# Start-up instruction patterns added to the constants stage: strided and narrow matmuls, and wide elementwise operations on scratch tiles

A Trainium2 kernel in Tile, reviewed for correctness before it was run.

## The reference

~~~python
import math
import jax, jax.numpy as jnp
from jax import lax
import numpy as np
D_MODEL = 1024
BATCH = 1
SEQ = 512
DEPTH = 2
CHUNK = 64
MEM_LEN = 256
Q_BLOCK = 128
RMS_EPS = 1e-6
NEG_INF = -1e30
FOX_HEAD_DIM = 64
FOX_HEADS = (D_MODEL // 2) // FOX_HEAD_DIM
DIFF_QK_DIM = 64
DIFF_V_DIM = 2 * DIFF_QK_DIM
DIFF_HEADS = (D_MODEL // 2) // DIFF_V_DIM
ATTN_IN_WIDTH = 3 * FOX_HEADS * FOX_HEAD_DIM + FOX_HEADS + DIFF_HEADS * (4 * DIFF_QK_DIM + DIFF_V_DIM)
MLSTM_HEADS = 4
MLSTM_V_DIM = D_MODEL // MLSTM_HEADS
MLSTM_QK_DIM = MLSTM_V_DIM // 2
MLSTM_CONV = 4
MLSTM_IN_WIDTH = 2 * MLSTM_HEADS * MLSTM_QK_DIM + 2 * MLSTM_HEADS * MLSTM_V_DIM + 2 * MLSTM_HEADS
XATTN_HEADS = 4
XATTN_HEAD_DIM = D_MODEL // XATTN_HEADS
D_FF = 256 * math.ceil(8 * D_MODEL / 3 / 256)
FFN_CONV = 3
N_EVEN = (DEPTH + 1) // 2
N_ODD = DEPTH // 2
kernel_name = "fox_diff_mlstm_convffn_hybrid"
def rms_norm(x, gain):
    x32 = x.astype(jnp.float32)
    y = x32 * lax.rsqrt(jnp.mean(x32 * x32, axis=-1, keepdims=True) + RMS_EPS)
    return (y * gain.astype(jnp.float32)).astype(x.dtype)
def causal_depthwise_conv(x, w):
    K = w.shape[0]
    S = x.shape[1]
    xp = jnp.pad(x, ((0, 0), (K - 1, 0), (0, 0)))
    y = xp[:, 0:S, :] * w[0]
    for tap in range(1, K):
        y = y + xp[:, tap:tap + S, :] * w[tap]
    return y
def split_heads(t, n_heads):
    B, S, _ = t.shape
    return t.reshape(B, S, n_heads, -1).transpose(0, 2, 1, 3)
def merge_heads(t):
    B, H, S, d = t.shape
    return t.transpose(0, 2, 1, 3).reshape(B, S, H * d)
def to_blocks(t, size):
    B, H, S = t.shape[:3]
    return jnp.moveaxis(t.reshape(B, H, S // size, size, *t.shape[3:]), 2, 0)
def from_blocks(t):
    nb, B, H, size = t.shape[:4]
    return jnp.moveaxis(t, 0, 2).reshape(B, H, nb * size, *t.shape[4:])
def forgetting_attention(q, k, v, log_f):
    S = q.shape[2]
    scale = q.shape[-1] ** -0.5
    F = jnp.cumsum(log_f, axis=-1)
    k_pos = jnp.arange(S)
    starts = jnp.arange(S // Q_BLOCK) * Q_BLOCK
    def block(args):
        start, q_b, F_b = args
        q_pos = start + jnp.arange(Q_BLOCK)
        logits = jnp.einsum('bhqd,bhkd->bhqk', q_b, k, preferred_element_type=jnp.float32) * scale
        logits = logits + F_b[..., :, None] - F[..., None, :]
        logits = jnp.where(k_pos[None, :] <= q_pos[:, None], logits, NEG_INF)
        p = jax.nn.softmax(logits, axis=-1)
        return jnp.einsum('bhqk,bhkd->bhqd', p.astype(v.dtype), v)
    out = lax.map(block, (starts, to_blocks(q, Q_BLOCK), to_blocks(F, Q_BLOCK)))
    return from_blocks(out)
def differential_attention(q1, q2, k1, k2, v, lam):
    S = q1.shape[2]
    scale = q1.shape[-1] ** -0.5
    k_chunk = jnp.arange(S) // CHUNK
    starts = jnp.arange(S // Q_BLOCK) * Q_BLOCK
    def block(args):
        start, q1_b, q2_b = args
        q_chunk = (start + jnp.arange(Q_BLOCK)) // CHUNK
        mask = k_chunk[None, :] <= q_chunk[:, None]
        l1 = jnp.einsum('bhqd,bhkd->bhqk', q1_b, k1, preferred_element_type=jnp.float32) * scale
        l2 = jnp.einsum('bhqd,bhkd->bhqk', q2_b, k2, preferred_element_type=jnp.float32) * scale
        p1 = jax.nn.softmax(jnp.where(mask, l1, NEG_INF), axis=-1)
        p2 = jax.nn.softmax(jnp.where(mask, l2, NEG_INF), axis=-1)
        p = p1 - lam * p2
        return jnp.einsum('bhqk,bhkd->bhqd', p.astype(v.dtype), v)
    out = lax.map(block, (starts, to_blocks(q1, Q_BLOCK), to_blocks(q2, Q_BLOCK)))
    return from_blocks(out)
def fox_diff_mixer(xn, w_in, fox_bf, lq1, lk1, lq2, lk2, subln, w_out, lambda_init):
    B, S, _ = xn.shape
    proj = xn @ w_in
    fw = FOX_HEADS * FOX_HEAD_DIM
    dqk = DIFF_HEADS * 2 * DIFF_QK_DIM
    cuts = np.cumsum([fw, fw, fw, FOX_HEADS, dqk, dqk]).tolist()
    fq, fk, fv, ff, dq, dk, dv = jnp.split(proj, cuts, axis=-1)
    log_f = jax.nn.log_sigmoid((ff + fox_bf).astype(jnp.float32)).transpose(0, 2, 1)
    fox_out = forgetting_attention(split_heads(fq, FOX_HEADS), split_heads(fk, FOX_HEADS),
                                   split_heads(fv, FOX_HEADS), log_f)
    dq = dq.reshape(B, S, DIFF_HEADS, 2, DIFF_QK_DIM).transpose(0, 2, 3, 1, 4)
    dk = dk.reshape(B, S, DIFF_HEADS, 2, DIFF_QK_DIM).transpose(0, 2, 3, 1, 4)
    lam = (jnp.exp(jnp.sum(lq1.astype(jnp.float32) * lk1.astype(jnp.float32)))
           - jnp.exp(jnp.sum(lq2.astype(jnp.float32) * lk2.astype(jnp.float32))) + lambda_init)
    d_out = differential_attention(dq[:, :, 0], dq[:, :, 1], dk[:, :, 0], dk[:, :, 1],
                                   split_heads(dv, DIFF_HEADS), lam)
    d_out = rms_norm(d_out, subln) * (1.0 - lambda_init)
    mixed = jnp.concatenate([merge_heads(fox_out), merge_heads(d_out)], axis=-1)
    return mixed @ w_out
def mlstm_chunkwise(q, k, v, i_pre, log_f):
    B, H, _, dqk = q.shape
    dv = v.shape[-1]
    causal = jnp.tril(jnp.ones((CHUNK, CHUNK), dtype=bool))
    def step(carry, xs):
        C, n, m = carry
        qc, kc, vc, ic, fc = xs
        b = jnp.cumsum(fc, axis=-1)
        g = b[..., -1]
        D = jnp.where(causal, b[..., :, None] - b[..., None, :] + ic[..., None, :], NEG_INF)
        inter = b + m[..., None]
        m_t = jnp.maximum(inter, jnp.max(D, axis=-1))
        w_inter = jnp.exp(inter - m_t)
        W = jnp.exp(D - m_t[..., None])
        qk = jnp.einsum('bhtd,bhsd->bhts', qc, kc) * W
        num = w_inter[..., None] * jnp.einsum('bhtd,bhde->bhte', qc, C) + jnp.einsum('bhts,bhse->bhte', qk, vc)
        den = w_inter * jnp.einsum('bhtd,bhd->bht', qc, n) + jnp.sum(qk, axis=-1)
        h = num / jnp.maximum(jnp.abs(den), jnp.exp(-m_t))[..., None]
        a = g[..., None] - b + ic
        m_new = jnp.maximum(g + m, jnp.max(a, axis=-1))
        decay = jnp.exp(g + m - m_new)
        wk = jnp.exp(a - m_new[..., None])
        C_new = decay[..., None, None] * C + jnp.einsum('bhs,bhsd,bhse->bhde', wk, kc, vc)
        n_new = decay[..., None] * n + jnp.einsum('bhs,bhsd->bhd', wk, kc)
        return (C_new, n_new, m_new), h
    init = (jnp.zeros((B, H, dqk, dv), jnp.float32), jnp.zeros((B, H, dqk), jnp.float32),
            jnp.zeros((B, H), jnp.float32))
    xs = (to_blocks(q, CHUNK), to_blocks(k, CHUNK), to_blocks(v, CHUNK),
          to_blocks(i_pre, CHUNK), to_blocks(log_f, CHUNK))
    _, h = lax.scan(step, init, xs)
    return from_blocks(h)
def mlstm_mixer(xn, w_in, conv_qk, b_i, b_f, head_norm, w_out):
    proj = xn @ w_in
    qkw = MLSTM_HEADS * MLSTM_QK_DIM
    vw = MLSTM_HEADS * MLSTM_V_DIM
    cuts = np.cumsum([2 * qkw, vw, MLSTM_HEADS, MLSTM_HEADS]).tolist()
    qk_pre, v, ig, fg, og = jnp.split(proj, cuts, axis=-1)
    qk = jax.nn.silu(causal_depthwise_conv(qk_pre, conv_qk))
    q, k = jnp.split(qk, 2, axis=-1)
    q = split_heads(q, MLSTM_HEADS).astype(jnp.float32) * (MLSTM_QK_DIM ** -0.5)
    k = split_heads(k, MLSTM_HEADS).astype(jnp.float32)
    v = split_heads(v, MLSTM_HEADS).astype(jnp.float32)
    i_pre = (ig + b_i).astype(jnp.float32).transpose(0, 2, 1)
    log_f = jax.nn.log_sigmoid((fg + b_f).astype(jnp.float32)).transpose(0, 2, 1)
    h = mlstm_chunkwise(q, k, v, i_pre, log_f)
    h = rms_norm(h, head_norm.reshape(MLSTM_HEADS, 1, MLSTM_V_DIM))
    h = merge_heads(h).astype(xn.dtype) * jax.nn.sigmoid(og)
    return h @ w_out
def memory_cross_attention(xn, memn, wq, wkv, wo):
    q = split_heads(xn @ wq, XATTN_HEADS)
    k, v = jnp.split(memn @ wkv, 2, axis=-1)
    k = split_heads(k, XATTN_HEADS)
    v = split_heads(v, XATTN_HEADS)
    logits = jnp.einsum('bhqd,bhmd->bhqm', q, k, preferred_element_type=jnp.float32) * (XATTN_HEAD_DIM ** -0.5)
    p = jax.nn.softmax(logits, axis=-1)
    out = jnp.einsum('bhqm,bhmd->bhqd', p.astype(v.dtype), v)
    return merge_heads(out) @ wo
def conv_ffn(xn, w_up, conv_w, conv_b, w_down):
    h = causal_depthwise_conv(xn @ w_up, conv_w) + conv_b
    g, u = jnp.split(h, 2, axis=-1)
    return (jax.nn.gelu(g) * u) @ w_down
def setup_inputs(seed: int = 0) -> dict:
    key = jax.random.key(seed)
    ks = iter(jax.random.split(key, 40))
    def nrm(shape, scale):
        return jax.random.normal(next(ks), shape, jnp.float32) * scale
    def gain(shape):
        return 1.0 + nrm(shape, 0.02)
    out_scale = (2.0 * D_MODEL) ** -0.5
    return {
        'x': nrm((BATCH, SEQ, D_MODEL), 1.0),
        'mem': nrm((BATCH, MEM_LEN, D_MODEL), 1.0),
        'mix_norm': gain((DEPTH, D_MODEL)),
        'xattn_norm': gain((DEPTH, D_MODEL)),
        'mem_norm': gain((DEPTH, D_MODEL)),
        'ffn_norm': gain((DEPTH, D_MODEL)),
        'attn_w_in': nrm((N_EVEN, D_MODEL, ATTN_IN_WIDTH), D_MODEL ** -0.5),
        'attn_fox_bf': jnp.linspace(1.0, 4.0, FOX_HEADS, dtype=jnp.float32) + nrm((N_EVEN, FOX_HEADS), 0.1),
        'diff_lq1': nrm((N_EVEN, DIFF_QK_DIM), 0.1),
        'diff_lk1': nrm((N_EVEN, DIFF_QK_DIM), 0.1),
        'diff_lq2': nrm((N_EVEN, DIFF_QK_DIM), 0.1),
        'diff_lk2': nrm((N_EVEN, DIFF_QK_DIM), 0.1),
        'diff_subln': gain((N_EVEN, DIFF_V_DIM)),
        'attn_w_out': nrm((N_EVEN, D_MODEL, D_MODEL), out_scale),
        'mlstm_w_in': nrm((N_ODD, D_MODEL, MLSTM_IN_WIDTH), D_MODEL ** -0.5),
        'mlstm_conv_qk': nrm((N_ODD, MLSTM_CONV, 2 * MLSTM_HEADS * MLSTM_QK_DIM), MLSTM_CONV ** -0.5),
        'mlstm_b_i': nrm((N_ODD, MLSTM_HEADS), 0.1),
        'mlstm_b_f': jnp.linspace(3.0, 6.0, MLSTM_HEADS, dtype=jnp.float32) + nrm((N_ODD, MLSTM_HEADS), 0.1),
        'mlstm_head_norm': gain((N_ODD, MLSTM_HEADS * MLSTM_V_DIM)),
        'mlstm_w_out': nrm((N_ODD, D_MODEL, D_MODEL), out_scale),
        'xattn_wq': nrm((DEPTH, D_MODEL, D_MODEL), D_MODEL ** -0.5),
        'xattn_wkv': nrm((DEPTH, D_MODEL, 2 * D_MODEL), D_MODEL ** -0.5),
        'xattn_wo': nrm((DEPTH, D_MODEL, D_MODEL), out_scale),
        'ffn_w_up': nrm((DEPTH, D_MODEL, 2 * D_FF), D_MODEL ** -0.5),
        'ffn_conv_w': nrm((DEPTH, FFN_CONV, 2 * D_FF), FFN_CONV ** -0.5),
        'ffn_conv_b': nrm((DEPTH, 2 * D_FF), 0.02),
        'ffn_w_down': nrm((DEPTH, D_FF, D_MODEL), (2.0 * D_FF) ** -0.5),
        'final_norm': gain((D_MODEL,)),
    }
def reference(x, mem, mix_norm, xattn_norm, mem_norm, ffn_norm,
              attn_w_in, attn_fox_bf, diff_lq1, diff_lk1, diff_lq2, diff_lk2, diff_subln, attn_w_out,
              mlstm_w_in, mlstm_conv_qk, mlstm_b_i, mlstm_b_f, mlstm_head_norm, mlstm_w_out,
              xattn_wq, xattn_wkv, xattn_wo,
              ffn_w_up, ffn_conv_w, ffn_conv_b, ffn_w_down, final_norm):
    for layer in range(DEPTH):
        j = layer // 2
        xn = rms_norm(x, mix_norm[layer])
        if layer % 2 == 0:
            lambda_init = 0.8 - 0.6 * math.exp(-0.3 * layer)
            mixed = fox_diff_mixer(xn, attn_w_in[j], attn_fox_bf[j], diff_lq1[j], diff_lk1[j],
                                   diff_lq2[j], diff_lk2[j], diff_subln[j], attn_w_out[j], lambda_init)
        else:
            mixed = mlstm_mixer(xn, mlstm_w_in[j], mlstm_conv_qk[j], mlstm_b_i[j], mlstm_b_f[j],
                                mlstm_head_norm[j], mlstm_w_out[j])
        x = x + mixed
        x = x + memory_cross_attention(rms_norm(x, xattn_norm[layer]), rms_norm(mem, mem_norm[layer]),
                                       xattn_wq[layer], xattn_wkv[layer], xattn_wo[layer])
        x = x + conv_ffn(rms_norm(x, ffn_norm[layer]), ffn_w_up[layer], ffn_conv_w[layer],
                         ffn_conv_b[layer], ffn_w_down[layer])
    return rms_norm(x, final_norm)
_drawn_inputs = setup_inputs
def setup_inputs(seed=0):
    import zlib
    import numpy as np
    out = dict(_drawn_inputs(seed))
    spreads = {}
    factors = {'mix_norm': 2.832,
     'xattn_norm': 8.0,
     'mem_norm': 8.0,
     'ffn_norm': 3.434,
     'diff_lk1': 8.0,
     'diff_lq2': 8.0,
     'diff_subln': 6.288,
     'mlstm_b_i': 64.0,
     'mlstm_head_norm': 8.0,
     'ffn_conv_b': 3.501,
     'final_norm': 9.711}
    for name, (base, spread) in spreads.items():
        noise = np.random.default_rng([zlib.crc32(name.encode()), seed]).standard_normal(out[name].shape)
        drawn = base * np.exp(spread * noise) if base else spread * noise
        out[name] = __import__('jax').numpy.asarray(drawn.astype(out[name].dtype))
    for name, factor in factors.items():
        out[name] = (out[name] * factor).astype(out[name].dtype)
    return out
~~~

## The kernel before

This version passed the check below.

Parts that the change does not touch are left out, as marked.

~~~python
import math
import numpy as np
import concourse.bass as bass
import concourse.tile as tile
from concourse import mybir
from concourse.masks import make_identity
F32 = mybir.dt.float32
F32R = mybir.dt.float32r
I32 = mybir.dt.int32
AF = mybir.ActivationFunctionType
ALU = mybir.AluOpType
AX = mybir.AxisListType
P = 128
SEQ = 512
DM = 1024
KB8 = DM // P
MEM = 256
DFF = 2816
NPAIR = DFF // P
CHUNKS = [(0, 4), (4, 4), (8, 4), (12, 4), (16, 6)]
SEVEN = (range(5, 21), range(5, 22))
EPS = 1e-6
X_AT, X_STEP = 2.6, 0.6
WARM = 12
DECAY_AT = 90.0
MEM_AT, MEM_STEP = (140.0, 90.0), (24.0, 16.0)
FILLS, FILL_AT, FILL_PRIO = 2, (210.0, 140.0), 99
SOFT_PRIO, OGATE_PRIO, V1_PRIO = 5, 18, 31
BIG = 1e30
BANKS = {"s": ("s", 2), "b": ("s", 2), "w": ("w", 2), "t": ("w", 2)}
FOX_Q, FOX_K, FOX_V, FOX_F, DIF_Q, DIF_K, DIF_V = 0, 512, 1024, 1536, 1544, 2056, 2568
VEC = {}
# ... lines 33 to 40 left out
NVEC = _at
def alternate(ap):
    return ap.rearrange("p (r k) -> p k r", r=2)
def banked(ps):
    return ps.rearrange("p (k r) -> p k r", r=2)
def restored(ps):
# ... lines 47 to 49 left out
ORDERED = ("vector", "scalar",)
# ... lines 51 to 117 left out
MM = 0.216
AHEAD = {"SP": 14.0, "POOL": 10.0, "ACT": 5.0, "DVE": 5.0}
# ... lines 120 to 126 left out
class Sched:
# ... lines 128 to 141 left out
    def run(self):
# ... lines 143 to 153 left out
        while any(todo.values()):
            best = None
            for e, ts in todo.items():
                soon, pick = inf, None
                for t in ts[:120]:
                    at = max(t.after, -99.0 if e == "-" else now[e])
                    ok = True
                    for d in t.deps:
                        if d.end is None:
# ... lines 163 to 196 left out
class InOrder:
# ... lines 198 to 201 left out
    def __getattr__(self, name):
        issue = getattr(self.engine, name)
        def call(*a, **k):
            i = issue(*a, **k)
            if self.last is not None and (self.on or self.next):
                self.tc.add_manual_dep(i.ins, self.last, self.info, reason="planned order")
# ... lines 208 to 210 left out
    def follow(self):
        self.next = True
class Engines:
    def __init__(self, tc, names):
# ... lines 215 to 223 left out
class Builder:
# ... lines 225 to 235 left out
    def til(self, pool, tag, shape=(P, 512), dtype=F32, bufs=None):
        return pool.tile(list(shape), dtype, tag=tag, name=self.nm(tag), bufs=bufs or 2)
    def pad(self, pool, n):
        if n:
            pool.tile([P, n // 4], F32, name=self.nm("pad"))
# ... lines 241 to 245 left out
    def weight_tiles(self):
        return [self.til(self.wp, tag, (P, 1024), dtype, bufs=3) for tag, dtype in (("raw", F32), ("wh", F32R), ("wl", F32R))]
    def weight(self, src, cols=1024):
        raw, hi, lo = self.weight_tiles()
        self.nc.sync.dma_start(raw[:, :cols], src)
        self.split(hi[:, :cols], lo[:, :cols], raw[:, :cols])
        return hi, lo
    def sub(self, lo, v, hi):
        self.nc.vector.tensor_tensor(out=lo, in0=v, in1=hi.bitcast(F32), op=ALU.subtract)
    def split(self, hi, lo, v):
        self.nc.scalar.copy(hi, v)
        self.sub(lo, v, hi)
    def mm3(self, out, wh, wl, xh, xl, first, last, parts=False):
        mm = self.nc.tensor.matmul
        out, xh, xl = banked(out), alternate(xh), alternate(xl)
        mm(out, wh, xh, start=first, stop=False, skip_group_check=parts)
        mm(out, wh, xl, start=False, stop=False, skip_group_check=parts)
        mm(out, wl, xh, start=False, stop=last, skip_group_check=parts)
    def proj(self, src, xh, xl, n=SEQ, nk=KB8):
        wh, wl = self.weight(src, nk * P)
        self.turn4 += 1
        ps = self.acc_bank(self.turn4 % 4)
        for k in range(nk):
            s = slice(k * P, (k + 1) * P)
            self.mm3(ps[:, :n], wh[:, s], wl[:, s], xh[k][:, :n], xl[k][:, :n], k == 0, k == nk - 1)
        return ps
    def p_proj(self, pl, src, xs, evac, chain, deps=(), kdeps=None, edeps=(), prio=None, n=SEQ, nk=KB8, order=None, etake=(), per=2, eorder=(), load=()):
# ... lines 273 to 276 left out
        for c, e in zip(cuts, cuts[1:] + [nk]):
            ks = order[c:e]
            def fn(c=c, ks=ks):
                if c == 0:
                    st["w"] = self.weight(src, nk * P)
                    st["ps"] = self.acc_bank(st["banks"][0])
                (wh, wl), (xh, xl) = st["w"], xs()
                for j, k in enumerate(ks):
                    s = slice(k * P, (k + 1) * P)
                    self.mm3(st["ps"][:, :n], wh[:, s], wl[:, s], xh[k][:, :n], xl[k][:, :n], c + j == 0, c + j == nk - 1)
            d = list(deps) if c == 0 else [last]
            for k in ks:
# ... lines 289 to 295 left out
    def p_proj_tok(self, pl, src, xs, ntok, evac, deps=(), kdeps=None, edeps=(), prio=None, n=512, etake=(), ready=None):
# ... lines 297 to 299 left out
        for k in range(KB8):
            def fn(k=k):
# ... lines 302 to 304 left out
                if k == 0:
                    st["ps"] = [self.acc_bank(b) for b in st["banks"]]
                (wh, wl), (xh, xl) = st["w"], xs()
                mm = self.nc.tensor.matmul
                ws = slice(k2 * n, (k2 + 1) * n)
                wh, wl = alternate(wh[:, ws]), alternate(wl[:, ws])
                for t in range(ntok):
                    ps = banked(st["ps"][t][:, :n])
                    ts = slice(t * P, (t + 1) * P)
                    mm(ps, xh[k][:, ts], wh, start=(k == 0), stop=False)
                    mm(ps, xh[k][:, ts], wl, start=False, stop=False)
                    mm(ps, xl[k][:, ts], wh, start=False, stop=(k == 7))
            first = k % per == 0
            last = pl.add(
# ... lines 319 to 328 left out
        ]
    def p_norm(self, pl, state, n, done, scale, eps, fin, deps=(), prio=None, after=0.0, fdeps=(), chain=(("A", 0.5),)):
        st = {}
        def one():
            st["r"] = self.rsqrt_cols(state["sq"], n, scale, eps)
        def two():
            fin(st["r"], self.bcast_cols(st["r"], n, *done))
# ... lines 336 to 355 left out
    def evac_tok(self, ps, r, hi, lo):
        nc = self.nc
        nc.scalar.activation(hi, ps, AF.Identity, scale=r)
        nc.vector.scalar_tensor_tensor(out=lo, in0=ps, scalar=r, in1=hi.bitcast(F32), op0=ALU.mult, op1=ALU.subtract)
    def rsqrt_cols(self, sq, n, scale, eps):
        nt = n // P
        ps = self.bank("b")
        for t in range(nt):
            self.nc.tensor.matmul(ps[:, 2 * t : 2 * t + 2], sq[:, t * P : (t + 1) * P], self.ones2[:], start=True, stop=True)
        return self.rsqrt(ps, nt, scale, eps)
    def rsqrt(self, ps, nt, scale, eps):
        nc = self.nc
        z = self.til(self.sp, "z", (P, 4))[:, :nt]
        zh = self.til(self.sp, "zh", (P, 4))[:, :nt]
        y = self.til(self.sp, "y", (P, 4))[:, :nt]
        a = self.til(self.sp, "a", (P, 4))[:, :nt]
        nc.vector.tensor_scalar(out=z, in0=ps[:, 0 : 2 * nt : 2], scalar1=float(scale), scalar2=float(eps), op0=ALU.mult, op1=ALU.add)
        nc.vector.tensor_scalar(out=y.bitcast(I32), in0=z.bitcast(I32), scalar1=-0.5, scalar2=1597463007.0, op0=ALU.mult, op1=ALU.add)
        nc.vector.tensor_scalar(out=zh, in0=z, scalar1=-0.5, scalar2=None, op0=ALU.mult)
# ... lines 375 to 378 left out
        return y
    def bcast_cols(self, r, n, pool=None, tag=None, bufs=2):
        nc = self.nc
        nt = n // P
# ... lines 383 to 387 left out
        for i, part in enumerate((rh, rl)):
# ... lines 389 to 394 left out
            )
            nc.tensor.matmul(banked(ps[:, :n]), self.onesr[:], alternate(dg[:, :nt, :].rearrange("p a b -> p (a b)")), start=i == 0, stop=i == 1)
        if pool is None:
            return restored(ps[:, :n])
        out = self.til(pool, tag, (P, n), bufs=bufs)
        nc.scalar.copy(folded(out[:, :n]), restored(ps[:, :n]))
        return out
# ... lines 402 to 412 left out
    def first_sums(self, st):
        ps = st["ps"] = self.bank("s")
        for t in range(4):
            self.nc.tensor.matmul(ps[:, 2 * t : 2 * t + 2], st["sq"][:, t * P : (t + 1) * P], self.ones2[:], start=True, stop=True)
    def squares(self, k, v, n, state):
        nc = self.nc
        if k == 0:
            state["sq"] = self.til(self.sp, "sq", bufs=1)
            nc.scalar.activation(state["sq"][:, :n], v, AF.Square)
        else:
            tmp = self.til(self.sp, "sqt", bufs=2)
            nc.scalar.activation(tmp[:, :n], v, AF.Square)
            nc.vector.tensor_tensor(out=state["sq"][:, :n], in0=state["sq"][:, :n], in1=tmp[:, :n], op=ALU.add)
    def gained(self, k, v, g, hi, lo):
        nc = self.nc
        nc.scalar.activation(hi, v, AF.Identity, scale=g)
        nc.vector.scalar_tensor_tensor(out=lo, in0=v, scalar=g, in1=hi.bitcast(F32), op0=ALU.mult, op1=ALU.subtract)
    def xprep(self, k, gain, gi, state):
        if gain is not None:
            if k == 0:
                self.xh, self.xl = [None] * 8, [None] * 8
            self.xh[k] = self.til(self.xp, f"xh{k}", dtype=F32R, bufs=1)
            self.xl[k] = self.til(self.xp, f"xl{k}", dtype=F32R, bufs=1)
            self.gained(k, self.x[k][:], self.col(gain, gi * 8 + k), self.xh[k][:], self.xl[k][:])
        self.squares(k, self.x[k][:], SEQ, state)
    def xnorm(self, state):
        self.r = self.rsqrt_cols(state["sq"], SEQ, 1.0 / DM, EPS)
        self.rb = self.bcast_cols(self.r, SEQ, self.sp, "rb", 1)
    def xadd(self, m, ps, reload=False):
        if reload:
            self.nc.sync.dma_start(self.x[m][:], self.t["x"][m])
        x = folded(self.x[m][:])
        self.nc.vector.tensor_tensor(out=x, in0=restored(ps[:]), in1=x, op=ALU.add)
    def constants(self):
        nc, cp = self.nc, self.cp
        self.ident = cp.tile([P, P], F32, name="ident")
        make_identity(nc, self.ident[:])
        self.onesr = cp.tile([P, P], F32R, name="ones")
        self.ones = self.onesr[:].bitcast(F32)
        nc.vector.memset(self.ones[:], 1.0)
        self.ones2 = cp.tile([P, 2], F32, name="ones2")
        nc.vector.memset(self.ones2[:], 1.0)
        self.selc = cp.tile([P, 12], F32, name="selc")
        nc.vector.tensor_tensor(out=self.selc[:, 0:8], in0=self.ident[:, 0:8], in1=self.ident[:, 32:40], op=ALU.add)
        nc.vector.tensor_tensor(out=self.selc[:, 8:12], in0=self.ident[:, 64:68], in1=self.ident[:, 96:100], op=ALU.add)
        self.warm = cp.tile([P, 3], F32, name="warm")
        nc.scalar.activation(self.warm[:, :2], self.ones2[:], AF.Exp)
        ps = self.acc_bank(0)
        for _ in range(WARM):
            nc.tensor.matmul(ps[:, :P], self.ones[:], self.ones[:], start=True, stop=True)
        self.vec = cp.tile([P, NVEC], F32, name="vec")
        nc.scalar.dma_start(self.vec[:, :8], self.t["vec"][:, :8])
    def gate_weights(self, src, m, parts):
        nc = self.nc
        raw = self.til(self.sp, "gw", (P, 8, m), bufs=1)
        nc.scalar.dma_start(raw[:], src)
        both = self.til(self.wp, "wh", (P, 1024), F32R, bufs=3)[:, : 8 * parts[-1][2]].rearrange("p (a b) -> p a b", a=8)
        nc.vector.memset(both.bitcast(F32), 0.0)
        for a, hi, lo, n in [(p[0], p[1], p[2] - p[3], p[3]) for p in parts]:
            h = both[:, :, hi : hi + n]
            nc.vector.tensor_copy(h, raw[:, :, a : a + n])
            self.sub(both[:, :, lo : lo + n], raw[:, :, a : a + n], h)
        return both
    def p_gate(self, pl, weights, w, evac, kdeps=None, edeps=(), prio=0):
        st = {}
        last = None
        for k in range(KB8):
            def fn(k=k):
                if k == 0:
                    st["g"] = weights()
                    st["ps"] = self.bank("w")
                mm = self.nc.tensor.matmul
                mm(banked(st["ps"][:w, :]), st["g"][:, k, :], alternate(self.xh[k][:]), start=(k == 0), stop=False)
                mm(banked(st["ps"][:w, :]), st["g"][:, k, :], alternate(self.xl[k][:]), start=False, stop=(k == 7))
            last = pl.add(fn, 2 * MM, [last, *(kdeps or {}).get(k, [])], prio, take=("w",) if k == 0 else ())
        return pl.add(lambda: evac(st["ps"]), 0, [last, *edeps], prio, free=("w",), chain=(("A", 0.5), ("D", 0.6), ("D", 0.6), ("D", 0.4)))
    def gate_rows(self, out, ps, hi, lo, n, bias):
        nc = self.nc
        t = self.til(self.sp, "sqt")[:n, :]
        nc.scalar.copy(folded(t), restored(ps[lo : lo + n, :]))
        nc.vector.tensor_tensor(out=folded(t), in0=restored(ps[hi : hi + n, :]), in1=folded(t), op=ALU.add)
        nc.vector.tensor_tensor(out=t, in0=t, in1=self.rb[:n, :], op=ALU.mult)
        nc.vector.tensor_scalar(out=out, in0=t, scalar1=self.col(bias)[:n, :], scalar2=None, op0=ALU.add)
    def load_vec(self):
        self.nc.sync.dma_start(self.vec[:, 8:], self.t["vec"][:, 8:])
    def log_sigmoid_sum(self, z, h, pool, ta, tb, tc, na=2):
        nc = self.nc
        g = lambda tag: self.til(pool, tag, (P, SEQ), bufs={"num": 4, ta: na}.get(tag, 2))[:h, :]
        e, w, l = g(ta), g(ta), g(tb)
        nc.scalar.activation(e, z, AF.Abs)
        nc.scalar.activation(e, e, AF.Exp, scale=-1.0)
        nc.vector.tensor_scalar(out=w, in0=e, scalar1=1.0, scalar2=None, op0=ALU.add)
        nc.scalar.activation(l, w, AF.Ln)
        nc.vector.tensor_scalar(out=w, in0=w, scalar1=-1.0, scalar2=None, op0=ALU.add)
        nc.vector.tensor_tensor(out=e, in0=e, in1=w, op=ALU.subtract)
        nc.vector.tensor_tensor(out=l, in0=l, in1=e, op=ALU.add)
        nc.vector.scalar_tensor_tensor(out=z, in0=z, scalar=0.0, in1=l, op0=ALU.min, op1=ALU.subtract)
        f = g(tc)
        nc.vector.tensor_tensor_scan(out=f, data0=self.ones[:h, 0:1].to_broadcast([h, SEQ]), data1=z, initial=0.0, op0=ALU.mult, op1=ALU.add)
        return f
    def split_rows(self, pool, *rows):
        t = pool.tile([P, SEQ], F32R, name=self.nm("rows"))
        self.nc.gpsimd.memset(t[:].bitcast(F32), 0.0)
        for n, v in enumerate(rows):
# ... lines 517 to 520 left out
            self.nc.scalar.copy(part[:h, :], hi.bitcast(F32))
            self.nc.vector.tensor_tensor(out=lo, in0=v, in1=part[:h, :], op=ALU.subtract)
        return t
    def bcast_row(self, rows, c):
        ps = self.bank("b")
        s = self.til(self.sp, "sel", (P, P), F32R)
        self.nc.vector.tensor_copy(s[:], self.selc[:, c : c + 1].to_broadcast([P, P]))
        self.nc.tensor.matmul(banked(ps[:]), s[:], alternate(rows[:]), start=True, stop=True)
        return restored(ps[:])
    def q_parts(self, ps):
# ... lines 531 to 555 left out
    def p_qk(self, pl, dq, dk, par, kdeps, edeps, prio):
# ... lines 557 to 565 left out
        return st, [q, k]
    def p_soft(self, pl, st, s, i, bias, deps, prio):
        nc, mp = self.nc, self.mp
        n = P * (i + 1)
        nn = max(n, 256)
        res = {}
        def score():
            qa, (ka, kb) = st["q"][s], st["k"][s]
            ps = self.bank("s")
            b = bias()
            qs = qa[:, i * P : (i + 1) * P]
            nc.tensor.matmul(banked(ps[:, :nn]), qs, alternate(ka[:, :nn]), start=True, stop=False)
            nc.tensor.matmul(banked(ps[:, :nn]), qs, alternate(kb[:, :nn]), start=False, stop=True)
            e = res["e"] = self.x[self.turns % 8]
            self.turns += 1
# ... lines 581 to 583 left out
            nc.vector.tensor_tensor_reduce(
                out=to, in0=got, in1=b, scale=1.0, scalar=3.0e38, op0=ALU.add, op1=ALU.min, accum_out=sm[:, 0:1]
            )
        def expo():
            e, sm = res["e"], res["sm"]
            nc.scalar.activation(e[:, :n], e[:, :n], AF.Exp, scale=-1.0, bias=sm[:, 0:1], accum_out=sm[:, 1:2])
            nc.vector.reciprocal(out=sm[:, 2:3], in_=sm[:, 1:2])
        a = pl.add(score, 2 * MM * nn / 512, deps, prio, take=("s", "e"), free=("s",), chain=(("D", 0.07 + 0.54 * n / 512),))
# ... lines 592 to 598 left out
    def turn(self, e, i, pt):
        nc = self.nc
        ps = self.bank("t")
        for j in range(i + 1):
            nc.tensor.transpose(ps[:, j * P : (j + 1) * P], e[:, j * P : (j + 1) * P], self.ident[:])
        n = min(i + 1, 3)
        copy = nc.scalar.copy if i % 2 else nc.vector.tensor_copy
# ... lines 606 to 608 left out
    def weigh(self, v, cols, pt):
        ps = self.bank("w")
        for j in range(4):
            at = 1024 if j == 3 else 640 * j
            self.nc.tensor.matmul(ps[:, j * P : 512], v[j][:, cols], pt[:, at : at + 512 - j * P], start=(j == 0), stop=(j == 3))
        return ps
    def p_values(self, pl, src, edeps, prio, kdeps=None, ready=None):
        out = [None] * 4
        def evac(t, ps):
            out[t] = self.til(self.mp, "v", bufs=8)
            self.nc.scalar.activation(out[t][:], ps, AF.Identity, scale=self.r[:, t : t + 1])
        return out, self.p_proj_tok(pl, src, self.xs, 4, evac, edeps=edeps, prio=prio, kdeps=kdeps, etake=("v",), ready=ready)
    def lam(self):
# ... lines 622 to 631 left out
        nc.scalar.activation(ln[:], ly[:], AF.Ln)
        nc.vector.tensor_tensor(out=ln[:], in0=le[:], in1=ln[:], op=ALU.subtract)
        nc.vector.tensor_scalar(out=ln[:], in0=ln[:], scalar1=1e-4, scalar2=-1e-4, op0=ALU.min, op1=ALU.max)
        nc.vector.scalar_tensor_tensor(out=le[:], in0=ln[:], scalar=1.0, in1=ly[:], op0=ALU.add, op1=ALU.mult)
        self.nlam = self.til(self.sp, "nlam", (P, 1), bufs=1)
        nc.vector.tensor_scalar(out=self.nlam[:], in0=le[:, 1:2], scalar1=le[:, 0:1], scalar2=-0.2, op0=ALU.subtract, op1=ALU.add)
    def mix0(self):
        nc, t, tc = self.nc, self.t, self.tc
        with tc.tile_pool(name="mix0", bufs=1, reuse_waits="tile") as mp:
            self.mp = mp
            self.kbt = [[mp.tile([P, 512], F32R, name=f"kb{s}{i}") for i in range(2)] for s in range(2)]
# ... lines 643 to 645 left out
            NTA = 3
            sub8 = self.warm[:, 2:3]
            dmask = mp.tile([P, 512], F32, name="dmask")
            nc.vector.memset(dmask[:], 0.0)
            nc.vector.memset(dmask[0:64, 448:512], BIG)
            mh, ml = ([None if k in (2, 3) else mp.tile([P, SEQ], F32R, name=f"{n}{k}") for k in range(8)] for n in ("mh", "ml"))
# ... lines 652 to 655 left out
            self.x = [self.xp.tile([P, SEQ], F32, name=f"x{k}") for k in range(KB8)]
# ... lines 657 to 702 left out
            for h in range(4):
# ... lines 704 to 710 left out
                for i in range(4):
                    n = P * (i + 1)
                    bias = lambda n=n: dmask[:, 512 - n : 512]
                    r1, a1, b1 = self.p_soft(pl, st, 0, i, bias, qk, p + SOFT_PRIO)
                    r2, a2, b2 = self.p_soft(pl, st, 1, i, bias, qk, p + SOFT_PRIO)
                    def both(r1=r1, r2=r2, n=n):
                        e1, s1, e2, s2 = r1["e"], r1["sm"], r2["e"], r2["sm"]
                        nc.vector.tensor_tensor(out=s2[:, 3:4], in0=s2[:, 2:3], in1=self.nlam[:], op=ALU.mult)
                        nc.scalar.activation(e2[:, :n], e2[:, :n], AF.Copy, scale=s2[:, 3:4])
                        nc.vector.scalar_tensor_tensor(out=e1[:, :n], in0=e1[:, :n], scalar=s1[:, 2:3], in1=e2[:, :n], op0=ALU.mult, op1=ALU.add)
                    c = pl.add(both, 0, [b1, b2], p + SOFT_PRIO, free=("e",), chain=(("D", 0.08), ("A", 0.1 + 0.45 * n / 512), ("D", 0.07 + 0.6 * n / 512)))
# ... lines 722 to 742 left out
            for p_ in range(4):
# ... lines 744 to 762 left out
                for i in range(4):
                    n = P * (i + 1)
                    for h, s, pt, fb, b, got, ts in items:
                        def bias(i=i, n=n, fb=fb):
                            fm = self.til(mp, "tb")
                            nc.gpsimd.affine_select(
                                out=fm[:, :n], in_=fb["b"][:, :n], pattern=[[-1, n]], compare_op=ALU.is_ge, fill=BIG, base=i * P, channel_multiplier=1
                            )
                            return fm[:, :n]
                        r1, a1, b1 = self.p_soft(pl, st, s, i, bias, qk + [b], p + SOFT_PRIO)
                        def norm1(r1=r1, n=n):
                            e, sm = r1["e"], r1["sm"]
# ... lines 775 to 779 left out
                def weigh(p_=p_, pts=[i[2] for i in items], v=v):
                    ps = self.bank("w")
                    for j in range(4):
                        at = 1024 if j == 3 else 640 * j
                        for s in range(2):
                            c = p_ * P + 64 * s
                            nc.tensor.matmul(
                                ps[64 * s : 64 * s + 64, j * P : 512], v[j][:, c : c + 64], pts[s]["t"][:, at : at + 512 - j * P],
                                start=(j == 0), stop=(j == 3), tile_position=(0, 64 * s),
# ... lines 789 to 800 left out
            self.p_fill(pl, 0, FILL_AT[0], FILL_PRIO, FILLS)
            self.p_out(pl, t["wo0"], lambda: (mh, ml), kd, "xat", 0, [4, 5, 6, 7, 0, 1, 2, 3], 100, True, self.memnorm)
            pl.run()
            self.plan = pl
    def p_memory(self, pl, layer, at, step, order=()):
        nc, mp = self.nc, self.memp
        state, self.mem = {}, []
        self.memr = mp.tile([P, 2], F32, name=f"memr{layer}")
        self.pad(mp, 224)
        raws = {}
        def load(c):
            raws[c] = self.til(self.wp, "raw", (P, 1024), bufs=3)
            nc.sync.dma_start(raws[c][:], self.t["mem"][c])
        last = None
        for c in range(2):
            last = pl.add(lambda c=c: load(c), 0, (), 0, after=at + step * c - 10.0, order=[*order, last])
        done = {}
        for k in range(KB8):
            def prep(k=k):
                both = self.til(mp, "mem", (P, 2, MEM), F32R, bufs=8)
                self.mem.append((both[:, 0, :], both[:, 1, :]))
                hi, lo = self.mem[k]
                raw = raws[k // 4][:, k % 4 * MEM : k % 4 * MEM + MEM]
                self.squares(k, raw, MEM, state)
                self.gained(k, raw, self.col("mem", layer * 8 + k), hi, lo)
            done[k] = [pl.add(prep, 0, (), 0, after=at + step * (k // 4) + (k % 4) * 0.7, order=[last], chain=(("A", 0.71), ("D", 0.4)), load=(("D", 0.4),))]
        def fin(r, rb):
            nc.vector.tensor_copy(self.memr[:], r)
# ... lines 829 to 833 left out
    def p_fill(self, pl, layer, after, prio, blocks):
        self.fills = []
        for b in range(blocks):
            st = {}
            last = None
            for m in (2 * b, 2 * b + 1):
                for k in range(0, KB8, 4):
                    def fn(m=m, k=k, st=st):
                        if k == 0:
                            st["w"] = self.weight(self.t["xk"][layer, m])
                            if m % 2 == 0:
                                st["ps"] = self.acc_bank(st["banks"][0])
                        (wh, wl), (xh, xl) = st["w"], self.mems()
                        ps = st["ps"][:, m % 2 * MEM : m % 2 * MEM + MEM]
                        for j in range(k, k + 4):
                            s = slice(j * P, (j + 1) * P)
                            self.mm3(ps, wh[:, s], wl[:, s], xh[j], xl[j], j == 0, j == 7)
                    first = k == 0
                    last = pl.add(
# ... lines 853 to 857 left out
    def xattn(self, layer):
        nc, t, tc = self.nc, self.t, self.tc
        with tc.tile_pool(name=f"xa{layer}", bufs=1, reuse_waits="tile") as mp:
# ... lines 861 to 863 left out
            kth = mp.tile([P, KB8, MEM], F32R, name=f"kth{layer}")
            ktl = mp.tile([P, KB8, MEM], F32R, name=f"ktl{layer}")
            self.pad(mp, 64)
            vh = mp.tile([P, 2, DM], F32R, name=f"xvh{layer}")
            vl = mp.tile([P, 2, DM], F32R, name=f"xvl{layer}")
# ... lines 869 to 872 left out
            for h in range(4):
# ... lines 874 to 920 left out
                for i in range(4):
                    res = {}
                    sl = slice(i * P, (i + 1) * P)
                    def score(h=h, qs=qs, res=res, sl=sl):
# ... lines 925 to 929 left out
                        sm = res["sm"] = self.til(self.sp, "sm", (P, 4), bufs=12)
                        nc.vector.tensor_reduce(out=sm[:, 0:1], in_=sp[:, :MEM], axis=AX.X, op=ALU.max, negate=True)
                        nc.scalar.activation(folded(e[:]), restored(sp[:, :MEM]), AF.Exp, bias=sm[:, 0:1], accum_out=sm[:, 1:2])
                    def scaled(res=res):
                        e, sm = res["e"], res["sm"]
                        nc.vector.reciprocal(out=sm[:, 2:3], in_=sm[:, 1:2])
                        nc.vector.tensor_scalar(out=e[:], in0=e[:], scalar1=sm[:, 2:3], scalar2=None, op0=ALU.mult)
                    def turn(res=res, sl=sl, pts=pts):
                        tp = self.bank("t")
                        for j in range(2):
                            nc.tensor.transpose(tp[:, j * P : (j + 1) * P], res["e"][:, j * P : (j + 1) * P], self.ident[:])
                        self.split(pts["h"][:, :, sl], pts["l"][:, :, sl], tp[:, :MEM].rearrange("p (a b) -> p a b", b=P))
                    a = pl.add(score, 3 * MM, ke + qe, p + 5, take=("s", "e"), free=("s",), chain=(("D", 0.35), ("A", 0.5)))
# ... lines 943 to 962 left out
    def ffn(self, layer):
        with self.tc.tile_pool(name=f"ff{layer}", bufs=1, reuse_waits="tile") as mp:
            self.ffn_steps(layer, mp)
    def ffn_steps(self, layer, mp):
        nc, t = self.nc, self.t
        sc = Sched(raw=3, h=3, s2=1, s4=1, a22=1, sa=3, sb=2, ra=2, hs=2, c=1, dr=2, v=1, u2=1, u3=1, act=10, acc=4, s=2, w=2)
        add = sc.add
        tt = lambda n: 0.055 + 1.06e-3 * n
        act = lambda n: 0.1 + 0.83e-3 * n
        ACV, STT = 0.71, 0.66
# ... lines 973 to 975 left out
        HALF = [slice(0, 256), slice(256, 512)]
# ... lines 977 to 982 left out
        RAWS = {"raw": (self.wp, 1024, 3), "dr": (mp, 512, 2), "sa": (mp, 1024, 3), "sb": (mp, 512, 2), "ra": (mp, 512, 2)}
        def raw_tile(st, tag):
            pool, n, bufs = RAWS[tag]
            st[tag] = self.til(pool, tag, (P, n), bufs=bufs)
            return st[tag]
        def load(st, tag, src, cols, at):
# ... lines 989 to 992 left out
        def parts(st):
            st["wh"], st["wl"] = (self.til(self.wp, n, (P, 1024), F32R, bufs=3) for n in ("wh", "wl"))
        def weight(src, cols, at, tag="raw"):
            st = {}
            l = load(st, tag, src, cols, at - 9.0)
            def hi():
                parts(st)
                nc.scalar.copy(st["wh"][:, :cols], st[tag][:, :cols])
            h = add("ACT", act(cols), hi, [l], at - 3.0, [("h", st)])
            lo = add("DVE", tt(cols), lambda: self.sub(st["wl"][:, :cols], st[tag][:, :cols], st["wh"][:, :cols]), [h], at - 2.0, (), [(tag, st)])
            return st, lo
        def block(src, nk, xs, at, bank, deps, steps, tag="raw"):
            st, lo = weight(src, nk * P, at, tag)
            last = None
            per = nk // steps
            for c in range(steps):
                def fn(c=c):
                    if c == 0:
                        st["ps"] = self.acc_bank(st["_acc"]) if bank == "acc" else self.bank(bank)
                    for k in range(c * per, (c + 1) * per):
                        s = slice(k * P, (k + 1) * P)
                        xh, xl = xs(k)
                        self.mm3(st["ps"][:], st["wh"][:, s], st["wl"][:, s], xh, xl, k == 0, k == nk - 1)
                last = pe(0.65 * per, fn, [lo, last, *deps], [(bank, st)] if c == 0 else (), [("h", st)] if c == steps - 1 else ())
            return st, last
        X_LAST = 0.8
# ... lines 1019 to 1022 left out
        def norm():
# ... lines 1024 to 1026 left out
            def sums():
                n["ps"] = self.bank("s")
                for i in range(4):
                    nc.tensor.matmul(n["ps"][:, 2 * i : 2 * i + 2], prev["sq"][:, i * P : (i + 1) * P], self.ones2[:], start=True, stop=True)
            def root():
                self.r = self.rsqrt(n["ps"], 4, 1.0 / DM, EPS)
# ... lines 1033 to 1041 left out
        th, tl = ([mp.tile([P, 1024], F32R, name=f"t{i}{layer}{k}", tag=f"t{i}{k}") for k in range(4)] for i in "hl")
        formed, pads = [], []
        hs2 = [mp.tile([P, 2, 514], F32, name=f"hs{layer}{i}") for i in range(2)]
        for h in hs2:
            nc.gpsimd.memset(h[:, :, 0:2], 0.0)
        def forms(k, at):
            st = {}
            def scaled(j):
                if j == 0:
                    st["t"] = hs2[st["_hs"]][:, :, 2:514]
                nc.scalar.activation(st["t"][:, j, :512], self.x[k + 4 * j][:], AF.Identity, scale=self.col("ffn", layer * 8 + k + 4 * j))
            def first():
                st["r"] = raw_tile(st, "sa")[:]
                tt_(out=st["r"][:, T1], in0=st["t"][:, 0, 0:256], in1=st["t"][:, 0, 256:512], op=ALU.subtract)
                tt_(out=st["r"][:, T3], in0=st["t"][:, 1, 256:512], in1=st["t"][:, 0, 256:512], op=ALU.subtract)
            def second(to, a, b):
                nc.vector.scalar_tensor_tensor(out=st["r"][:, to], in0=st["r"][:, a], scalar=-1.0, in1=st["t"][:, 1, b], op0=ALU.mult, op1=ALU.subtract)
            T1, T3, T2, T4 = (slice(256 * i, 256 * i + 256) for i in range(4))
            tt_ = nc.vector.tensor_tensor
# ... lines 1061 to 1067 left out
        def tail(p, st, deps, at):
# ... lines 1069 to 1071 left out
            def conv(j):
# ... lines 1073 to 1075 left out
                nc.scalar.activation(
                    st["c_"][:, j, :], hs()[:, j, 2:514], AF.Identity, scale=self.col("cw", (layer * 3 + 2) * 44 + blk), bias=self.col("cb", layer * 44 + blk)
                )
            def tap(j, n):
# ... lines 1080 to 1116 left out
        def seven(p, fill):
# ... lines 1118 to 1124 left out
            SB = lambda: sb["sb"][:]
            b1 = load(sa, "sa", up2[p][:, :, :512], 1024, at - 20.0)
            b1 = onto(lambda: sa["sa"][:], lambda: A2, 1024, [b1], at - 16.0)
            l2 = load(r2, "raw", A1, 1024, at - 12.0)
            l1 = load(a22, "ra", A2[:, 512:], 512, at - 6.0)
            def small(s, tag):
                if tag == "s4" and not pads:
                    pads.append(self.pad(mp, 64))
                s["wh"], s["wl"] = (self.til(mp, tag + i, (P, 512), F32R, bufs=1) for i in "hl")
            def split(s, cols, deps, due, alloc, take, raw, free=()):
                def hi():
                    alloc()
                    nc.scalar.copy(s["wh"][:, :cols], raw())
                h = add("ACT", act(cols), hi, deps, due - 3.0, take)
                return add("DVE", tt(cols), lambda: self.sub(s["wl"][:, :cols], raw(), s["wh"][:, :cols]), [h], due - 2.0, (), free)
            def s2_():
                tt_(out=raw_tile(sb, "sb")[:], in0=sa["sa"][:, 512:], in1=r2["raw"][:, :512], op=ALU.add)
            b2 = add("DVE", tt(512), s2_, [b1, l2], at - 5.0, [("sb", sb)])
            w3 = split(f3, 1024, [l2], at, lambda: parts(f3), [("h", f3)], lambda: r2["raw"][:])
            w2 = split(s2, 512, [b2], at, lambda: small(s2, "s2"), [("s2", s2)], SB)
            w1 = split(f1, 1024, [b1], at + 1.0, lambda: parts(f1), [("h", f1)], lambda: sa["sa"][:])
            b4 = add("DVE", tt(512), lambda: tt_(out=SB(), in0=SB(), in1=r2["raw"][:, 512:], op=ALU.add), [w2], at - 1.5)
            w22 = split(a22, 512, [l1], at + 4.0, lambda: small(a22, "a22"), [("a22", a22)], lambda: a22["ra"][:], [("ra", a22)])
            w4 = split(s4, 512, [b4], at + 5.0, lambda: small(s4, "s4"), [("s4", s4)], SB, [("sb", sb)])
            joined([w1, b2], at, [("sa", sa)])
            joined([w3, b2, b4], at, [("raw", r2)])
            def product(s, c, xh, xl, bank, first):
                for k in range(4):
                    w = slice(c + k * P, c + (k + 1) * P)
                    self.mm3(st[bank][:, :256], s["wh"][:, w], s["wl"][:, w], xh(k), xl(k), first and k == 0, k == 3, True)
            X = lambda h, l: (lambda k: (self.xh, self.xl)[0][k + 4 * h][:, HALF[l]], lambda k: self.xl[k + 4 * h][:, HALF[l]])
            T = lambda i: (lambda k: th[k][:, 256 * i : 256 * i + 256], lambda k: tl[k][:, 256 * i : 256 * i + 256])
# ... lines 1157 to 1162 left out
            get = rows(st, at + 2.0)
            def copied(tag, scale):
                st[tag] = self.til(mp, tag, (P, 256), bufs=1)
                nc.scalar.activation(folded(st[tag][:]), bank("Y")(), AF.Copy, scale=scale)
# ... lines 1167 to 1171 left out
            AC = 0.42
# ... lines 1173 to 1237 left out
    def mix1(self):
        nc, t, tc = self.nc, self.t, self.tc
        H = 4
        with tc.tile_pool(name="mix1", bufs=1, reuse_waits="tile") as mp:
# ... lines 1242 to 1269 left out
            for nh in range(2):
# ... lines 1271 to 1273 left out
                ves.append(self.p_proj_tok(pl, t["mv"][nh], self.xs, 4, values, edeps=[norm], prio=2 if nh == 0 else V1_PRIO))
            def conv(ps, blk, scale, tag):
                hs = self.til(mp, "hs", (P, 576), bufs=1)
                nc.gpsimd.memset(hs[:, 0:3], 0.0)
# ... lines 1278 to 1397 left out
    def finish(self, mp, ah, al):
# ... lines 1399 to 1402 left out
        HALF = [slice(0, 256), slice(256, 512)]
# ... lines 1404 to 1454 left out
    def run(self):
        tc = self.tc
        M = bass.MemoryType.PSUM
        with (
            tc.tile_pool(name="cp", bufs=1) as self.cp,
            tc.tile_pool(name="xp", bufs=1) as self.xp,
            tc.tile_pool(name="sp", bufs=1) as self.sp,
            tc.tile_pool(name="wp", bufs=1) as self.wp,
            tc.tile_pool(name="acc", bufs=1, space=M) as self.acc,
            tc.tile_pool(name="aux", bufs=1, space=M) as self.aux,
        ):
# ... lines 1466 to 1468 left out
            for layer in range(2):
                with tc.tile_pool(name=f"mem{layer}", bufs=1, reuse_waits="tile") as self.memp:
# ... lines 1471 to 1531 left out
def kernel(**inputs):
# ... lines 1533 to 1536 left out
    for name, a in layout(inputs).items():
        arrays[f"in_{name}_dram"] = a
        t[name] = nc.dram_tensor(f"in_{name}_dram", a.shape, mybir.dt.from_np(a.dtype), kind="ExternalInput").ap()
    t["y"] = nc.dram_tensor("out_0_dram", [SEQ // P, P, DM], F32, kind="ExternalOutput").ap()
# ... lines 1541 to 1546 left out
~~~

## The change

The change adds a block of extra instructions to `constants()`, right after the warm-up matmuls. `patterns` issues float32r matmuls with several moving widths and stationary strides into the warm-up PSUM bank. `elementwise` issues pairs of Vector and Scalar instructions at several lengths and operand forms, using scratch tiles from the weight pool and a temporary wide pool. None of the results is used, so the rest of the kernel should compute what it did before.

~~~diff
--- before.py
+++ after.py
@@ -459,10 +459,50 @@
         nc.scalar.activation(self.warm[:, :2], self.ones2[:], AF.Exp)
         ps = self.acc_bank(0)
         for _ in range(WARM):
             nc.tensor.matmul(ps[:, :P], self.ones[:], self.ones[:], start=True, stop=True)
+        self.patterns(ps)
         self.vec = cp.tile([P, NVEC], F32, name="vec")
         nc.scalar.dma_start(self.vec[:, :8], self.t["vec"][:, :8])
+    def patterns(self, ps):
+        nc = self.nc
+        a = self.til(self.wp, "wh", (P, 1024), F32R, bufs=3)
+        nc.vector.memset(a[:].bitcast(F32), 1.0)
+        b = self.til(self.wp, "wh", (P, 1024), F32R, bufs=3)
+        nc.vector.memset(b[:].bitcast(F32), 1.0)
+        for n in (128, 256, 512):
+            for step in (1, 2, 4, 8):
+                for i in range(8):
+                    at = i % step
+                    lhs = b[:, at : at + 127 * step + 1 : step]
+                    nc.tensor.matmul(banked(ps[:, :n]), lhs, alternate(a[:, :n]), start=True, stop=True)
+        for i in range(8):
+            nc.tensor.matmul(ps[:, :64], b[:, :P], a[:, :64], start=True, stop=True)
+        r = [self.til(self.wp, tag, (P, 1024), F32, bufs=3) for tag in ("raw", "raw", "raw", "wl", "wl")]
+        with self.tc.tile_pool(name="wide", bufs=1) as pool:
+            self.elementwise(r, pool.tile([P, 4096], F32, name="big"))
+    def elementwise(self, r, big):
+        nc = self.nc
+        nc.vector.memset(big[:], 1.0)
+        nc.vector.memset(r[0][:], 1.0)
+        c = self.ones2[:, 0:1]
+        wide = lambda j, n: big[:][:, 2048 * j : 2048 * j + n]
+        for n in (512, 1024, 1536, 2048):
+            for _ in range(2):
+                nc.vector.tensor_tensor(out=wide(0, n), in0=wide(1, n), in1=wide(0, n), op=ALU.subtract)
+        for n in (512, 1024):
+            for _ in range(2):
+                nc.vector.scalar_tensor_tensor(out=r[3][:, :n], in0=r[0][:, :n], scalar=c, in1=r[3][:, :n], op0=ALU.mult, op1=ALU.add)
+            for _ in range(2):
+                nc.vector.tensor_scalar(out=r[3][:, :n], in0=r[0][:, :n], scalar1=c, scalar2=None, op0=ALU.mult)
+            for _ in range(2):
+                nc.scalar.activation(r[1][:, :n], r[0][:, :n], AF.Identity, scale=c, bias=c)
+            for _ in range(2):
+                nc.scalar.activation(r[1][:, :n], r[0][:, :n], AF.Identity, scale=c)
+            for _ in range(2):
+                nc.scalar.activation(r[1][:, :n], r[0][:, :n], AF.Copy, scale=0.5)
+            for _ in range(2):
+                nc.scalar.mul(r[1][:, :n], r[0][:, :n], c)
     def gate_weights(self, src, m, parts):
         nc = self.nc
         raw = self.til(self.sp, "gw", (P, 8, m), bufs=1)
         nc.scalar.dma_start(raw[:], src)
~~~

## The check

The check is the build for the chip, then a run in the instruction-level simulator with its race detector on. The run must end, and the outputs must be finite and agree with the reference within bounds. The ways it can end:

A. it passes
B. a data race: two accesses to the same memory (SBUF, PSUM or DRAM) that nothing orders, a PSUM bank conflict among them
C. a semaphore race: a wait that different increments can meet, or an increment or clear that is not ordered with a wait and can change what the wait sees
D. deadlock or hang: instructions wait on each other for ever, whether the build finds the cycle, the simulator stops, or the run times out
E. NaN or inf turns up in an output or on the way
F. wrong values: finite, but they differ from the reference by more than the check allows
G. a read of memory that was never written or still holds another tile's data, or an access out of bounds
H. the build refuses the kernel: no space, an operand or instruction that the hardware rules do not allow, or a check of the builder such as low-precision accumulation
I. the chip stops the program with an error

## The review, before the run

**PSUM.** All new matmuls write `ps`, the tile from `acc_bank(0)` that the warm-up loop already fills. Each uses `start=True, stop=True`, and the widths 64 to 512 fit one bank. They run in order on one engine, nothing reads the bank, and the next `proj` group there begins with `start`. Safe.

**Matmul operands.** `a` and `b` are both fully memset through `.bitcast(F32)` before use, as `onesr` and `gate_weights` already do. The largest stationary slice has `step` 8 and `at` 7. Its last index is 7 + 127·8 = 1023, inside 1024. `banked` and `alternate` see even widths. A strided float32r stationary operand and a plain 64-column output do not appear in the shown code, so a builder objection is possible but unlikely.

**Slots.** `wh` takes two of three slots. `raw` takes three tiles and `wl` two, each from `bufs=3`. `r[2]` and `r[4]` are never written, so they never claim a slot, and `pad` already leaves tiles unwritten. Nothing waits in a circle. F32 instead of F32R under tag `wl` has the same byte size.

**Space.** `big` is 4096·4 = 16 KiB per partition. It lives in a pool closed before `patterns` returns, apparently ahead of the large `mix0` pool. Later tiles over those bytes are ordered by the tile releases.

**`wide` operands.** `big` is memset whole. `wide(0, n)` spans 0..n and `wide(1, n)` spans 2048..2048+n, with n at most 2048. Initialised and in range.

**Scalar-engine operations.** These read `r[0]`, which is memset over 1024 columns, and `c` from `ones2`. They write `r[1]` without reading it. Pointer scale and bias on Identity already occur in `tail`. `nc.scalar.mul` with a pointer operand is new in the shown code, but an ordinary form.

**The place of least trust is `r[3]`.** `elementwise` initialises only two things: `nc.vector.memset(big[:], 1.0)` and `nc.vector.memset(r[0][:], 1.0)`. The first instruction that touches `r[3]` is `scalar_tensor_tensor(out=r[3][:, :n], in0=r[0][:, :n], scalar=c, in1=r[3][:, :n], ...)` at n = 512.

`r[3]` is the first tile of tag `wl` and has no earlier writer. `patterns` only creates it, and the memsets there go to `a` and `b`. The instruction is both the first write, which gives the tile its slot, and a read of all 512 columns through `in1`. A dependency on an earlier write cannot help, because no such write exists.

`constants()` builds `ident` and the other constants, so it should run before any `weight` call. The `wl` slot has then never been written and holds the simulator's NaN fill. The result is 1·1 + NaN = NaN in all 512 columns, and the second repeat reads that back. At n = 1024 columns 512 to 1023 would be read unwritten too, except that the intervening `tensor_scalar` pair covers only columns 0 to 511. So a second unwritten range is also read.

The bad values do not reach `y`. `tensor_scalar` overwrites `r[3]`, and later `wl` tiles are written by `sub` before use. Only a check of outputs alone would miss this. A check on reads or intermediate values stops at the first `scalar_tensor_tensor`. The error may be worded as a NaN rather than as an unwritten read, but the cause is the unwritten operand. A memset of `r[3]` beside the one of `r[0]` would close it.

**Numerics elsewhere.** `wide(0, n)` stays a small integer, since it is repeatedly replaced by 1 minus itself. All other values are finite.

Chances: A 0.13, B 0.01, C 0.01, D 0.02, E 0.28, F 0.01, G 0.48, H 0.05, I 0.01.

Forecast: G

## The result

The version read memory that it had not written, or went out of bounds.

~~~text
RuntimeError: Attempt to read data for sbuf tensor wl_7_211 (id: 15) accessed memory that's uninitialized
~~~

## The repair

A later version passed the same check. Against the failing version:

~~~diff
--- before.py
+++ after.py
@@ -478,18 +478,19 @@
         for i in range(8):
             nc.tensor.matmul(ps[:, :64], b[:, :P], a[:, :64], start=True, stop=True)
         r = [self.til(self.wp, tag, (P, 1024), F32, bufs=3) for tag in ("raw", "raw", "raw", "wl", "wl")]
         with self.tc.tile_pool(name="wide", bufs=1) as pool:
             self.elementwise(r, pool.tile([P, 4096], F32, name="big"))
     def elementwise(self, r, big):
         nc = self.nc
         nc.vector.memset(big[:], 1.0)
         nc.vector.memset(r[0][:], 1.0)
+        nc.vector.memset(r[3][:], 1.0)
         c = self.ones2[:, 0:1]
         wide = lambda j, n: big[:][:, 2048 * j : 2048 * j + n]
         for n in (512, 1024, 1536, 2048):
             for _ in range(2):
                 nc.vector.tensor_tensor(out=wide(0, n), in0=wide(1, n), in1=wide(0, n), op=ALU.subtract)
         for n in (512, 1024):
             for _ in range(2):
                 nc.vector.scalar_tensor_tensor(out=r[3][:, :n], in0=r[0][:, :n], scalar=c, in1=r[3][:, :n], op0=ALU.mult, op1=ALU.add)
             for _ in range(2):
~~~

## Why

`r[3]` is the first of the two `wl` tiles made in `patterns`. That call reserves a name and shape only; no line there writes the tile. `elementwise` then starts with `nc.vector.memset(big[:], 1.0)` and `nc.vector.memset(r[0][:], 1.0)`, and no other memset in it covers the tiles in `r`.

The first instruction to touch `r[3]` is this one, at n = 512:

`nc.vector.scalar_tensor_tensor(out=r[3][:, :n], in0=r[0][:, :n], scalar=c, in1=r[3][:, :n], op0=ALU.mult, op1=ALU.add)`

It names `r[3]` both as `out` and as `in1`. As the tile's first write it gives the tile its slot, and in the same instruction it reads columns 0 to 511 of that slot. There is no earlier write for Tile to order it after. The simulator therefore refused the read, and the message names a `wl` tile as "uninitialized".

The message gives no line, but the code leaves one candidate. The other `wl` tile, `r[4]`, is never used. All other `wl` tiles were already in the version that passed, and those of `weight` are written by `sub` before any matmul reads them. All instructions on `r[3]` write it, so they keep code order among themselves, and the n = 512 instruction is the first.

A second unwritten range stood behind the first. At the end of the n = 512 trip, the `tensor_scalar` pair has filled columns 0 to 511 only. The n = 1024 `scalar_tensor_tensor` would then read columns 512 to 1023, still unwritten. The run ended before that point, so this is read from the code and not run.

The repair is one line, `nc.vector.memset(r[3][:], 1.0)`, and nothing else changes. It covers all 1024 columns, so it closes both ranges. It also gives the tile a first write, and the read in `in1` becomes an ordinary read-after-write that Tile orders. The column values stay finite: 1 + 1 = 2, then 3, and `tensor_scalar` puts them back to 1.

This cures the fault and does not merely silence the check, because the operand now holds a defined value. Another small finite value would have served as well as 1.0, since nothing reads `r[3]` outside `elementwise`. The other tiles need nothing: `r[1]` is only written, and `r[2]` and `r[4]` are not touched.

The repaired version passed with every other added line unchanged. That also clears the strided float32r stationary operands, the 64-column matmuls, the 16 KiB `big` tile and `nc.scalar.mul` with a pointer operand under this check.

The evidence does not show what value the simulator would have computed had it allowed the read.

## On a chip

By the code, it would do no harm to the result: the instruction would compute with whatever bytes the slot held, `tensor_scalar` overwrites all 1024 columns by the end, and `r[3]` feeds no output. No run on a chip is shown, and nothing shown says what SBUF holds there at start-up.

## The review in hindsight

The review was right and named the exact operand. The deciding step was to set the two memsets of `elementwise` against every tile that is read there, which left `in1=r[3][:, :n]` with no earlier writer. It also found the second unwritten range at n = 1024, and its proposed memset of `r[3]` is the repair that was made.

One real flaw remains. The review computed onward, "The result is 1·1 + NaN = NaN in all 512 columns", as if the read were carried out, then allowed that the error "may be worded as a NaN" and gave E 0.28. The tool refused the read itself. In this run the message names the read of uninitialized memory and no computed NaN, so that share belonged to G.

## What to carry to other kernels

When scratch tiles are added for instructions whose results are thrown away, list each tile that appears as an input and find its first write, just as for real data. An instruction that uses the same columns of one tile as both output and input does not initialise them for its own read: that read needs an earlier write. Where the length grows over a loop, check that the initialisation spans the largest length, because a later trip can reach columns that earlier trips never wrote.
